# Transformer layer with two gated feed-forwards, matrix memory, convolution and gated embedding

A Trainium2 kernel in Tile, and a series of changes to it. Each change is traced through the code, then its result is given.

The kernel keeps 1024 prompt columns and 8 sample columns as feature-major tiles and splits the operands of its products into a high and a low float32r part, so that three matmuls make one product. Large products run through `pair` and `segment` as seven block products, whose weight combinations `wcomb` builds in seven tiles of a nine-slot ring with one buffer per tag. The second `ffn` streams hidden values through DRAM scratch and ends in `tail2`; then `gate`, `part` and `tile_end` form the gated embedding term, normalise it and store `y_prompt`. The tensor engine fills PSUM tiles from `unit_ps` and `aux`, the scalar and vector engines empty them, and most loads are issued on the sync queue. Tile derives waits from tile accesses, while `issue_after` only adds ordering edges to an instruction recorded earlier.

## The inputs

The reference program's inputs, by name, type and shape:

~~~text
x_prompt: float32 [1, 1024, 1024]
x_sample: float32 [8, 1, 1024]
p_prompt: float32 [1, 1, 1024, 256]
p_sample: float32 [1, 8, 1, 256]
state_C: float32 [1, 8, 4, 256, 256]
state_n: float32 [1, 8, 4, 256]
state_m: float32 [1, 8, 4]
state_conv: float32 [1, 8, 2, 1024]
w_in: float32 [1, 1024, 9224]
b_in: float32 [1, 9224]
m_norm_g: float32 [1, 4, 256]
w_a: float32 [1, 1024, 1024]
w_b: float32 [1, 1024, 1024]
conv_w: float32 [1, 3, 1024]
conv_b: float32 [1, 1024]
w_mix: float32 [1, 1024, 1024]
ffn1_wi: float32 [1, 1024, 5632]
ffn1_wo: float32 [1, 2816, 1024]
ffn2_wi: float32 [1, 1024, 5632]
ffn2_wo: float32 [1, 2816, 1024]
w_pg: float32 [1, 1024, 1024]
w_pp: float32 [1, 256, 1024]
ln_g: float32 [1, 4, 1024]
ln_b: float32 [1, 4, 1024]
~~~

## The kernel

This version passes the check below. Parts that the changes do not touch are left out, as marked.

~~~python
from contextlib import ExitStack, nullcontext
from functools import partial
import concourse.bass as bass
import concourse.tile as tile
from concourse import mybir
from concourse._compat import with_exitstack
F32 = mybir.dt.float32
R = mybir.dt.float32r
I32 = mybir.dt.int32
AF = mybir.ActivationFunctionType
OP = mybir.AluOpType
PSUM = bass.MemoryType.PSUM
D = 1024
NT = 1032
L = 1024
B = 8
H = 4
DH = 256
FF = 2816
NHID = FF // 128
Q0, K0, V0, O0, I0 = 0, 1024, 2048, 3072, 4096
CB0, CC0, CH0, GA0, GB0 = 4104, 5128, 6152, 7176, 8200
ALPHA = 2.0 ** 0.25
EPS = 1e-5
BLK = [(0, 384), (384, 384), (768, 264)]
HW = 516
BN = (256, 260)
BM = 260
BLK4 = [(i // 2 * HW + i % 2 * BN[0], BN[i % 2]) for i in range(4)]
BIG = 1e30
def F_(ap):
    return ap.bitcast(F32)
def ccol(c):
    return c // 4 * HW + c % 4 * 128
def v2(t):
    return t[:, 0:NT].rearrange("p (b n) -> p b n", n=HW)
def smp(t):
    return v2(t)[:, :, 512:516]
def half_cols(t):
    return slice(t * 516, t * 516 + 516)
def p24(t):
    return t.rearrange("p (b r) -> p b r", r=4)
@with_exitstack
def layer_kernel(ctx: ExitStack, tc: tile.TileContext, I, O):
    nc = tc.nc
    V, S, G, T, DQ = nc.vector, nc.scalar, nc.gpsimd, nc.tensor, nc.sync
    sb = ctx.enter_context(tc.tile_pool(name="sb", bufs=1))
    rawp = ctx.enter_context(tc.tile_pool(name="raw", bufs=3))
    tmpp = ctx.enter_context(tc.tile_pool(name="tmp", bufs=4))
    stp = ctx.enter_context(tc.tile_pool(name="st", bufs=4))
    psp = ctx.enter_context(tc.tile_pool(name="ps", bufs=1, space=PSUM))
    WN = ["w0", "w1", "w2", "w3", "cd"]
    def gen(i, dt=F32, n=NT):
        tag = f"a{i}" if isinstance(i, int) else i
        return sb.tile([128, 1024 if tag in WN else 4 * BM], dt, name=tag, tag=tag)[:, :1024 if tag in WN else n]
    WS = [f"w{i}" for i in range(6)]
    WX = ["e0", "e1", "cd"]
    RING = ["w0", "w1", "w2", "w3", "cd", "w4", "w5", "e0", "e1"]
    SR, SN = [], {}
    def sreg(dt=F32):
        t = sb.tile([128, 8 * BM], dt, name="sreg", tag="sreg")
        if dt == F32:
            SR[:] = [t]
            SN["v"] = [[t[:, i * HW + c:i * HW + c + n] for c, n in BLK4[:2]] for i in range(4)]
        return t
    def tmp(n=BM):
        return tmpp.tile([128, BM], F32, name="tmp", tag="tmp")[:, :n]
    NMM = 4
    def mm(n=512):
        return psp.tile([128, 512], F32, name="mm", tag="mm", bufs=NMM)[:, :n]
    def unit_ps(n=512):
        turn["n"] += 1
        return mm(n) if turn["n"] % 5 else psp.tile([128, 512], F32, name="pn", tag="pn", bufs=1)[:, :n]
    turn = {"n": 0}
    def aux(n=512):
        return psp.tile([128, 512], F32, name="aux", tag="aux", bufs=7 - NMM)[:, :n]
    ident = sb.tile([128, 128], F32, name="ident")
    maskb = sb.tile([128, 128], F32, name="maskb")
    onesm = sb.tile([128, 128], F32, name="onesm")
    ones = sb.tile([128, 1], F32, name="ones")
    mhalf = sb.tile([128, 1], F32, name="mhalf")
    zer = sb.tile([128, 1], F32, name="zer")
# ... lines 83 to 86 left out
    ji = tmpp.tile([128, 128], I32, name="ji", tag="tmp")
# ... lines 88 to 90 left out
    ring = {"slots": WS + WX, "i": 0}
    def slot():
        s = ring["slots"][ring["i"] % len(ring["slots"])]
        ring["i"] += 1
        return gen(s, R)
    def set_ring(slots):
        ring["slots"] = slots
        ring["i"] = 0
    def wload(src, k, n, dst=None, raw=None, eng=None):
        if raw is None:
            raw = rawp.tile([128, 512], F32, name="raw", tag="raw")[:, :k * n]
            DQ.dma_start(raw.rearrange("p (k n) -> p k n", n=n), src)
        s = slot() if dst is None else dst
        hi, lo = s[:, :k * n], s[:, 512:512 + k * n]
        S.copy(hi, raw)
        (eng or V).tensor_tensor(lo, raw, F_(hi), op=OP.subtract)
        return hi.rearrange("p (k n) -> p k n", n=n), lo.rearrange("p (k n) -> p k n", n=n)
    def wcol_src(w, c0, a):
        return w[a * 128:(a + 4) * 128, c0:c0 + 128].rearrange("(k p) n -> p k n", p=128)
    def wcol(w, c0, k0=0, k1=8, raws=()):
        out = []
        for i, a in enumerate(range(k0, k1, 4)):
            hi, lo = wload(wcol_src(w, c0, a), 4, 128, raw=raws[i] if raws else None)
            out += [(hi[:, j, :], lo[:, j, :]) for j in range(4)]
        return out
    def wrow(w, rows, half, dst=None):
        t = [wload(w[r:r + 128, half * 512:(half + 1) * 512].rearrange("p (k n) -> p k n", n=128), 4, 128,
                   gen(dst[i], R) if dst else None) for i, r in enumerate(rows)]
        return [[(hi[:, j, :], lo[:, j, :]) for hi, lo in t] for j in range(4)]
    def unit(ps, ws, xs, i0=0, n=None):
        n = len(ws) if n is None else n
        for i, ((wh, wl), (xh, xl)) in enumerate(zip(ws, xs), i0):
            T.matmul(ps, wh, xh, start=(i == 0), stop=False)
            T.matmul(ps, wh, xl, start=False, stop=False)
            last = T.matmul(ps, wl, xh, start=False, stop=(i == n - 1))
        return last.ins
    def cols(hs, ls, b, blk=BLK):
        c0, n = blk[b]
        return [(h[:, c0:c0 + n], l[:, c0:c0 + n]) for h, l in zip(hs, ls)]
    X = {"h": None, "l": None}
    def bs(t, b, blk=BLK):
        c0, n = blk[b]
        return t[:, c0:c0 + n]
    def proj(ws, b, blk=BLK):
        ps = mm(blk[b][1])
        unit(ps, ws, cols(X["h"], X["l"], b, blk))
        return ps
    def x7():
        return [[[None, None] for _ in range(8)] + [n] for n in BN]
    def xset(X7, j, q, slot_):
        t = gen(slot_, R, 4 * BM) if isinstance(slot_, (int, str)) else slot_
        X7[j][q] = t[:, :4 * X7[8]].rearrange("p (a n) -> p a n", n=X7[8])
    def xparts(X7, j, kp):
        t = X7[j][kp // 2]
        return t[:, 2 * (kp % 2)], t[:, 2 * (kp % 2) + 1]
    def xplain(X7, c, m):
        return xparts(X7, ((0, 1), (7, 6))[c // 2][m // 4], m % 4)
    def hilo(dst, src):
        order_["hi"] = S.copy(dst[0], src).ins
        order_["lo"] = V.tensor_tensor(dst[1], src, F_(dst[0]), op=OP.subtract).ins
    def xsplit(X7, rows, c):
        for m in range(8):
            hilo(xplain(X7, c, m), bs(rows[m], c, BLK4))
            order_.setdefault(("x", m), order_["hi"])
    def xsums(X7, rows, s, kp):
        b11, b12, b21, b22 = (bs(rows[kp + i], c, BLK4) for i in (0, 4) for c in (s, s + 2))
        t1, t2, t3, t4 = (tmp(X7[8]) for _ in range(4))
        V.tensor_tensor(t1, b12, b11, op=OP.subtract)
        G.tensor_tensor(t3, b22, b12, op=OP.subtract)
        V.tensor_tensor(t2, b22, t1, op=OP.subtract)
        G.tensor_tensor(t4, t2, b21, op=OP.subtract)
        for j, t in ((2, t2), (4, t1), (3, t4), (5, t3)):
            hilo(xparts(X7, j, kp), t)
    def late_sums(X7, rows, slots):
        tslot(X7, 0, slots[0])
        def piece(kp):
            if kp == 2:
                tslot(X7, 1, slots[1])
            xsums(X7, rows, 1, kp)
        beside.extend([partial(piece, kp)] for kp in range(4))
# ... lines 171 to 177 left out
    def wcomb(raws):
        lo_, up = raws
        g = lo_.shape[1]
        a11, a21, a12, a22 = lo_[:, :, 0:128], lo_[:, :, 128:256], up[:, :, 0:128], up[:, :, 128:256]
        def put(src):
            s = slot()
            hi, lo = (s[:, i * 512:i * 512 + g * 128].rearrange("p (k n) -> p k n", n=128) for i in range(2))
            S.copy(hi, src)
            V.tensor_tensor(lo, src, F_(hi), op=OP.subtract)
            return hi, lo
        def fresh():
            return rawp.tile([128, 512], F32, name="raw", tag="raw")[:, :g * 128].rearrange("p (k n) -> p k n", n=128)
        s1, s2, s3 = fresh(), fresh(), fresh()
        out = [put(a11)]
        V.tensor_tensor(s1, a21, a22, op=OP.add)
        G.tensor_tensor(s3, a11, a21, op=OP.subtract)
        out.append(put(a12))
        V.tensor_tensor(s2, s1, a11, op=OP.subtract)
        out.append(put(s2))
        out.append(put(a22))
        out.append(put(s1))
        s4 = fresh()
        G.tensor_tensor(s4, a12, s2, op=OP.subtract)
        out.append(put(s3))
        out.append(put(s4))
        return out
    xscr = tc.dram_tile([8, 128, NT], F32, name="xscr")
    rscr = tc.dram_tile([8, 128, NT], F32, name="rscr")
    def xtiles(c, slots):
        ts = [gen(i)[:, :D] for i in slots]
        xload(c, ts, 0, D)
        return ts
    def xload(c, ts, a, b):
        for i, st in enumerate(ts):
            DQ.dma_start(st[:, a:b], I["x_prompt"][0, (2 * c + i) * 128:(2 * c + i + 1) * 128, a:b])
    WARM = 3, 3
    def warm(n):
        ps = aux(128)
        for i in range(n):
            T.matmul(ps, ident, ident, start=True, stop=True)
    def xinput(c, ts, rows):
        c0 = BLK4[c][0]
        for m in range(0, 8, 2):
# ... lines 221 to 232 left out
    cbuf = sb.tile([128, 8, 16], F32, name="cbuf")
# ... lines 234 to 236 left out
    pc = sb.tile([128, 176], F32, name="pc")
# ... lines 238 to 252 left out
    def col(i):
        return pc[:, i:i + 1]
    def bcol(c0, m):
        return col(c0 // 128 + m) if c0 < 4096 else col(32 + (c0 - CB0) // 128 + m)
    def lng(l, m):
        return col(72 + l * 8 + m)
    def lnb(l, m):
        return col(104 + l * 8 + m)
    def cw(j, m):
        return col(136 + j * 8 + m)
    def cbias(m):
        return col(160 + m)
    def gn(i):
        return col(168 + i)
    NPL = 2
    SUM = G
    def ln_sum(s1, src, m, b, blk=BLK):
        if m == 1:
            SUM.tensor_tensor(s1, bs(src[0], b, blk), bs(src[1], b, blk), op=OP.add)
        elif m > 1:
            (V if m == 7 else SUM).tensor_tensor(s1, s1, bs(src[m], b, blk), op=OP.add)
    order_ = {}
    def ln_block(l, b, src, s1, s2, blk=BLK, rows=False):
        for _ in ln_halves(l, b, src, s1, s2, blk, rows):
            pass
    def ln_halves(l, b, src, s1, s2, blk=BLK, rows=False):
        n = blk[b][1]
        if b == 3 and l == 2:
# ... lines 281 to 324 left out
    def product(ps, w, xs, start, stop):
        for kp, (xh, xl) in enumerate(xs):
            wh, wl = (t[:, kp] for t in w)
            T.matmul(ps, wh, xh, start=start and kp == 0, stop=False, skip_group_check=True)
            T.matmul(ps, wh, xl, start=False, stop=False, skip_group_check=True)
            T.matmul(ps, wl, xh, start=False, stop=stop and kp == len(xs) - 1, skip_group_check=True)
    beside = []
    def pair(ws, XS, subs, out, first=False):
        live = {}
        def step(j, s):
            w = ws[j]
            xs = XS(j, s) if callable(XS) else [xparts(XS[s], j, kp) for kp in range(4)]
            P = live.setdefault(s, {})
# ... lines 338 to 342 left out
            elif j == 1:
                ps = aux(BN[s])
                product(ps, w, xs, True, True)
                out(0, s, lambda d: V.tensor_tensor(d, snap[0], ps, op=OP.add))
            elif j == 2:
                product(P["A"], w, xs, False, False)
                order_["snap"] = S.copy(snap[1], P["A"]).ins
            elif j == 3:
                ps = aux(BN[s])
                product(ps, w, xs, True, True)
                order_["snap"] = S.copy(snap[2], ps).ins
            elif j == 4:
                P["E"] = mm(BN[s])
                product(P["E"], w, xs, True, False)
                order_["snap"] = S.copy(snap[3], P["E"]).ins
            elif j == 5:
                A = P["A"]
                product(A, w, xs, False, True)
                out(1, s, lambda d: V.scalar_tensor_tensor(d, snap[2], -1.0, A, op0=OP.mult, op1=OP.add))
                out(1, s + 2, lambda d: V.tensor_tensor(d, snap[3], A, op=OP.add))
            else:
                E = P["E"]
                product(E, w, xs, False, True)
                out(0, s + 2, lambda d: V.tensor_tensor(d, snap[1], E, op=OP.add))
        for j, s in [(j, s) for js in ((0, 1), (2, 3, 4, 5, 6)) for s in subs for j in js] if first else \
                [(j, s) for j in range(7) for s in subs]:
            step(j, s)
            with tc.issue_after(order_["snap"]):
                for f in beside.pop(0) if beside else ():
                    f()
    def ffn(wi, wo, l, XS, enter, xlate, raws, sgs, RTs, res, groups, plains, tail, extra=None):
        hsum = tc.dram_tile([7, NHID // 2, 128, HW], F32, name=f"hsum{l}")
        hscr = tc.dram_tile([NHID, 128, NT], F32, name=f"hscr{l}")
        def hidden(k, ws, sg, first):
            def out(i, c, fn):
                d = bs(sg[i], c, BLK4)
                if k == 0:
                    fn(d)
                    S.activation(d, d, AF.Silu)
                else:
                    t = tmp(BN[c % 2])
                    fn(t)
                    V.scalar_tensor_tensor(d, d, 0.5, t, op0=OP.mult, op1=OP.mult)
            pair(ws, XS, (0, 1), out, first)
        def spill(p, sg):
            if 2 * p in tail_slots:
                for i in range(2):
                    DQ.dma_start(hscr[2 * p + i], sg[i])
                return
            h = slice(0, HW), slice(HW, NT)
            for j, i, c in ((0, 0, 0), (1, 1, 0), (6, 1, 1)):
                DQ.dma_start(hsum[j, p], sg[i][:, h[c]])
            for q in range(2):
                b11, b12, b21, b22 = (bs(sg[i], c, BLK4) for i in range(2) for c in (q, q + 2))
                t1, t2, t4 = (tmp(BN[q]) for _ in range(3))
                V.tensor_tensor(t1, b12, b11, op=OP.subtract)
                G.tensor_tensor(b12, b22, b12, op=OP.subtract)
                V.tensor_tensor(t2, b22, t1, op=OP.subtract)
                G.tensor_tensor(t4, t2, b21, op=OP.subtract)
                for j, t in ((4, t1), (2, t2), (3, t4)):
                    DQ.dma_start(bs(hsum[j, p], q, BLK4), t)
            DQ.dma_start(hsum[5, p], sg[0][:, h[1]])
        def wi_raw(p, k):
            i = 2 * p + k
            return wraw(wi, k * FF + p * 256, raws[2 * (i % 2):2 * (i % 2) + 2])
# ... lines 408 to 410 left out
        early = []
        def wearly(q, a, raw):
            order_["early"] = DQ.dma_start(raw.rearrange("p (k n) -> p k n", n=128), wcol_src(wi, q // 2 * FF + q % 2 * 128, a)).ins
            if a == 0:
                early.append([])
            early[q].append(raw)
        def halves(c):
            wp.extend(([], []))
            for a in (0, 4):
                for q in range(2):
                    with tc.issue_after(order_["x", a + 3]):
                        wp[q] += wcol(wi, q * 128, a, a + 4, raws=[early[q][a // 4]])
                    if a == 0:
                        first.append(unit_ps(BLK4[c][1]))
                    unit(first[q], wp[q][a:], [xplain(XS[c % 2], c, m) for m in range(a, a + 4)], a, 8)
            del early[:2]
        def plain(c):
            if early and not wp:
                halves(c)
            for k in range(2):
                for i in range(2):
                    if len(wp) < 4:
                        wp.append(wcol(wi, k * FF + i * 128, raws=early.pop(0) if early else ()))
                    if first:
                        ps = first.pop(0)
                    else:
                        ps = unit_ps(BLK4[c][1])
                        unit(ps, wp[2 * k + i], [xplain(XS[c % 2], c, m) for m in range(8)])
                    d = bs(sg[i], c, BLK4)
                    if k == 0:
                        S.activation(d, ps, AF.Silu)
                    else:
                        with tc.high_priority():
                            V.scalar_tensor_tensor(d, d, 0.5, ps, op0=OP.mult, op1=OP.mult)
                        DQ.dma_start(bs(hscr[i], c, BLK4), d)
        enter(plain, wearly)
        sreg()
        wr = wi_raw(1, 0)
        with tc.issue_after(order_["entered"]) if l else nullcontext():
            w0 = wcomb(wr)
            xlate()
        for p in range(1, NHID // 2):
            for k in range(2):
                w = w0 if p == 1 and k == 0 else wcomb(wi_raw(p, k))
                if k == 0 and p > 1:
                    sg = [gen(sgs[2 * ((p + 1) % 2) + i]) for i in range(2)]
                hidden(k, w, sg, p == 1 and k == 0)
            spill(p, sg)
        def split_load(t, src):
            hi, lo = t
            DQ.dma_start(F_(lo), src)
            S.copy(hi, F_(lo))
            V.tensor_tensor(lo, F_(lo), F_(hi), op=OP.subtract)
            return hi, lo
        RT = []
        for m in range(8):
            RT.append(gen(RTs[m]))
            DQ.dma_start(RT[m], res[m])
            S.activation(RT[m], RT[m], AF.Copy, scale=ALPHA)
        def segment(ps_, parts, n, i):
            g = len(ps_)
            rw = []
            for q in range(2):
                t = gen(raws[2 * (i % 2) + q])[:, :g * 256].rearrange("p (k n) -> p k n", n=256)
                DQ.dma_start(t, wo[ps_[0] * 256:(ps_[0] + g) * 256, n * 256:(n + 1) * 256].rearrange(
                    "(k t p) n -> t p k n", t=2, p=128)[q])
                rw.append(t)
            w = wcomb(rw)
            def add(i, c, ps, op=OP.add):
                r = bs(RT[2 * n + i], c, BLK4)
                with tc.high_priority():
                    V.tensor_tensor(r, r, ps, op=op)
            A, E = {}, {}
            for j, s in [(j, s) for j in range(7) for s in range(2)]:
                if j in (0, 4):
                    (E if j else A)[s] = unit_ps(BN[s])
                ps = (aux(BN[s]) if j % 2 and j < 5 else E[s] if j in (4, 6) else A[s])
                product(ps, w[j], [tuple(bs(u, s, BLK4) for u in parts[j, k]) for k in range(g)],
                        j not in (2, 5, 6), j not in (0, 2, 4))
# ... lines 490 to 497 left out
        for ps_, slots in groups:
            parts = {}
            for j in range(7):
                for k, p in enumerate(ps_):
                    t = gen(slots[j * len(ps_) + k], R)
                    parts[j, k] = split_load((t[:, 0:HW], t[:, HW:NT]), hsum[j, p])
            for n in range(4):
                segment(ps_, parts, n, i)
                i += 1
        hid = {}
        def ounit(js, w, m, b, blk=BLK):
            ps = unit_ps(blk[b][1])
            unit(ps, w, cols([hid[j][0] for j in js], [hid[j][1] for j in js], b, blk))
            r = bs(RT[m], b, blk)
            with tc.high_priority():
                V.tensor_tensor(r, r, ps, op=OP.add)
        for gi, rows_ in enumerate(plains):
            js = [j for j, _ in rows_]
            for j, ss in rows_:
                hid[j] = split_load([gen(x, R) for x in ss], hscr[j])
            rows = [j * 128 for j in js]
            if gi < len(plains) - 1:
                for half in range(2):
                    ws = wrow(wo, rows, half)
                    for q in range(4):
                        for b in range(3):
                            ounit(js, ws[q], half * 4 + q, b)
            else:
                if extra:
                    r = ring["slots"][ring["i"] % 9:] + ring["slots"][:ring["i"] % 9]
                    set_ring(r)
                    ws = wrow(wo, rows, 0, r[0:5] + extra[0:1]) + wrow(wo, rows, 1, extra[1:] + r[5:])
                else:
                    ws = wrow(wo, rows, 0) + wrow(wo, rows, 1)
                tail(RT, lambda m, b, blk: ounit(js, ws[m], m, b, blk))
    X1 = x7()
    rows1 = []
    def enter1(plain, wearly):
        ts = {0: [gen(i)[:, :D] for i in (16, 17)]}
        wt = [t[:, o:o + 512] for t in [gen(i) for i in (22, 10, 24)] for o in (0, 512)]
        wt += [rawp.tile([128, 512], F32, name="raw", tag="raw") for _ in range(2)]
        st = gen(18)[:, :D]
        DQ.dma_start(st[0:8], I["x_sample"][:, 0, :])
# ... lines 541 to 550 left out
        V.tensor_copy(xsv, ps[:, 0:64])
        rows1.extend(gen(i) for i in (19, 23, 32, 33, 11, 25, 34, 35))
        parts = {0: [(0, 0, 1), (1, 4, 5)], 2: [(7, 30, 31), (6, 26, 27)],
                 1: [(0, 2, 3), (1, 6, 7)], 3: [(7, None, None), (6, 28, 29)]}
        tslots = {2: [20, 21], 1: [8, 9], 3: [12, 13]}
        prev, sr = None, sreg(R)
        for c in (0, 2, 1, 3):
            if c:
                with tc.issue_after(order_["early"]):
                    ts[c] = xtiles(c, tslots[c])
            for j, *ss in parts[c]:
# ... lines 562 to 572 left out
    def tslot(X7, q, slots):
        for j, i in zip((2, 3, 4, 5), slots):
            xset(X7, j, q, i)
    def xlate1():
        tslot(X1[0], 0, (16, 20, 8, 12))
        tslot(X1[0], 1, (17, 21, 9, 13))
        for kp in range(4):
            xsums(X1[0], rows1, 0, kp)
        late_sums(X1[1], rows1, ((18, 22, 10, 24), (19, 23, 11, 25)))
# ... lines 582 to 585 left out
    RT1 = []
    def tail1(RT, last):
        RT1.extend(RT)
        RT1.append(last)
# ... lines 590 to 592 left out
    XP = x7()
# ... lines 594 to 611 left out
    def in_pair(c0):
        i = count["w"]
        count["w"] += 1
        return wcomb(wraw(w_in, c0, [praws[1 + (2 * i + q) % 3] for q in range(2)] if count["step"] == 0 else
                          praws[i % 2 * 2:i % 2 * 2 + 2]))
    nT = sb.tile([128, 2, 32], F32, name="nT")
# ... lines 618 to 633 left out
    eye8 = sb.tile([128, 64], F32, name="eye8")
    ji8 = tmpp.tile([128, 64], I32, name="ji8", tag="tmp")
    G.iota(ji8.rearrange("p (a b) -> p a b", b=8), pattern=[[1, 8], [-1, 8]], base=0, channel_multiplier=0)
    V.tensor_scalar(eye8, ji8, 0.0, None, op0=OP.is_equal)
    def sg(shape, name):
        return sb.tile(shape, F32, name=name)
# ... lines 640 to 648 left out
    def gate_weights():
        raw = rawp.tile([128, 64], F32, name="raw", tag="raw").rearrange("p (k n) -> p k n", n=8)
# ... lines 651 to 683 left out
        def z9(i):
            return z[:, i * 36:(i + 1) * 36]
        def z9v(i):
            return z9(i).rearrange("p (c k) -> p c k", k=4)
# ... lines 688 to 781 left out
    def conv_y(j, pre, y):
# ... lines 783 to 789 left out
        pl = stp.tile([128, 16], F32, name="st", tag="st")[:, 0:10]
# ... lines 791 to 798 left out
    def lin_store(dst, d, n, sm):
        for i in range(2):
            k = 2 * n + i
            if sm is not None:
                t = stp.tile([128, 16], F32, name="st", tag="st")[:, 0:8]
# ... lines 804 to 849 left out
    def conv(jj, w=None):
        pre_ = sg_pair()
        def out_c(i, c, fn):
            fn(bs(pre_[i], c, BLK4))
# ... lines 854 to 856 left out
        def out_h(i, c, fn):
            d, t = bs(pre_[i], c, BLK4), tmp(BN[c % 2])
            fn(t)
            V.scalar_tensor_tensor(d, t, bcol(CH0, 2 * jj + i), d, op0=OP.add, op1=OP.mult)
# ... lines 861 to 864 left out
        def out_b(i, c, fn):
            d, t = bs(y[i], c, BLK4), tmp(BN[c % 2])
            fn(t)
            V.scalar_tensor_tensor(d, t, bcol(CB0, 2 * jj + i), d, op0=OP.add, op1=OP.mult)
        pair(in_pair(CB0 + jj * 256), XP, (0, 1), out_b)
        for i in range(2):
            DQ.dma_start(yscr[2 * jj + i], y[i])
    def lin(dst, c0, n, fn_, scale=1.0, sm=None):
        d = sg_pair()
        def out(i, c, fn):
# ... lines 875 to 882 left out
    def val(h):
        d = lin(None, V0, h, AF.Identity)
        for c in range(8):
# ... lines 886 to 888 left out
            hi, lo = (tmpp.tile([128, BM], R, name="tmp", tag="tmp")[:, :256] for _ in range(2))
# ... lines 890 to 893 left out
        for i in range(2):
            vsm = stp.tile([128, 16], F32, name="st", tag="st")[:, 0:8]
# ... lines 896 to 910 left out
    def norm(num_, nr, n, em):
        st = stp.tile([128, 16], F32, name="st", tag="st").rearrange("p (i h) -> p i h", h=4)
        bn = stp.tile([128, 4 * 8], F32, name="bn", tag="bn", bufs=2).rearrange("p (h i) -> p h i", i=8)
# ... lines 914 to 935 left out
    PS = sb.tile([128, 128], R, name="ps_")
    def smp_load(i, t):
        DQ.dma_start(t[:, 0:64].rearrange("p (m b) -> p m b", b=8), smscr[i].rearrange("m p b -> p m b"))
        return t[:, 0:64].rearrange("p (h t b) -> p h t b", h=4, t=2)
# ... lines 940 to 965 left out
    def dec_query(h):
        e8 = eye8.rearrange("p (a b) -> p a b", b=8)
        for dt in range(2):
            V.tensor_tensor(dec["qd"][:, dt, :, 0:8], dec["q"][:, h, dt][:, None, :].to_broadcast([128, 8, 8]), e8,
                            op=OP.mult)
    def dec_load(n):
        h, s = divmod(n, 8)
        dec[n] = dec["cd"][n % 4].rearrange("p (t e) -> p t e", t=2)
        S.dma_start(dec[n], I["state_C"][0, s, h].rearrange("(t p) e -> p t e", p=128))
    def dec_value(n):
        S.dma_start(dec["vb"][n % 2], bass.AP(tensor=vscr.tensor, offset=vscr.offset + n * 256, ap=[[0, 128], [1, 256]]))
# ... lines 977 to 982 left out
    def dec_store(n):
        h, s = divmod(n, 8)
        S.dma_start(O["C_sample"][0, s, h].rearrange("(t p) e -> p t e", p=128), dec[n])
    def dec_product(n):
        h, s = divmod(n, 8)
        if s == 0:
            dec["pn"] = psp.tile([128, 512], F32, name="pn", tag="pn", bufs=1)
# ... lines 990 to 1004 left out
    def dec_norm(h):
        norm_end(*dec["norm"])
# ... lines 1007 to 1051 left out
    KH, KL, QH, QL = ((gen(i, R)[:, :D].rearrange("p (m n) -> p m n", n=128)) for i in r_[5:9])
    EP = gen(r_[0])[:, :D]
    S_ = sreg()
    num = S_[:, 0:NT].rearrange("p (h e) -> p h e", e=258)
    P = S_[:, NT:NT + 512]
    npc = S_[:, NT + 1024:NT + 1032]
    KC, QC, OC, VH, VL = ([None, None] for _ in range(5))
# ... lines 1059 to 1065 left out
    CX = [t.rearrange("p (h t e) -> p h t e", t=2, e=258)[:, i] for t in (gen(19), gen(33)) for i in range(2)]
    CSH, CSL = [], []
# ... lines 1068 to 1071 left out
    PHL = gen(22, R)[:, :D].rearrange("p (i h n) -> p i h n", i=2, n=128)
    def decay_rows(c):
        return EP[:, c % 2 * 512:c % 2 * 512 + 512]
# ... lines 1075 to 1082 left out
    YAS = {}
    def ya_new(t):
        YAS[t] = [tuple(gen((10, 0)[t] + 2 * h + i, R).rearrange("p (d n) -> p d n", n=516) for i in range(2))
                  for h in range(4)]
    def chunk(c):
# ... lines 1088 to 1099 left out
        PH, PL = PHL[:, 0], PHL[:, 1]
# ... lines 1101 to 1160 left out
    HB = BLK4[:2]
    YBT = {}
# ... lines 1163 to 1182 left out
    def wa_in(t, m):
        s = gen((18, 28, 23)[m % 3]).rearrange("p (d n) -> p d n", n=516)
        DQ.dma_start(s[:, 0], ascr[m][:, half_cols(t)])
        DQ.dma_start(s[:, 1], tbscr[m][:, half_cols(t)])
        return s, wcol(I["w_a"][0], m * 128)
    def wa_part(t, b, s, ws):
        ps = unit_ps(BN[b])
        unit(ps, ws, [tuple(bs(y[:, j % 2], b, HB) for y in YAS[t][j // 2]) for j in range(8)])
# ... lines 1191 to 1193 left out
    def wa_piece(m):
        s, ws = wa_in(0, m)
        for b in range(2):
            wa_part(0, b, s, ws)
        DQ.dma_start(yfscr[m][:, 0:516], s[:, 0])
# ... lines 1199 to 1205 left out
    def run(f):
        {"b": wb_piece, "y": yb_load, "a": lambda t, m: wa_piece(m)}[f[0]](*f[1:])
# ... lines 1208 to 1224 left out
    MHS, MLS = [17, 13, 15, 11, 19, 20, 21, 22], [16, 12, 14, 10, 31, 32, 33, 34]
    MH, ML = [gen(i, R) for i in MHS], [gen(i, R) for i in MLS]
    w_mix = I["w_mix"][0]
    r2 = []
    def mh_load(m):
        s = gen((29, 35)[m % 2])[:, :516]
        DQ.dma_start(s, yfscr[m][:, 0:516])
        hilo((MH[m][:, 0:516], ML[m][:, 0:516]), s)
    def r2_load(m):
        r2.append(gen((24, 25, 26, 27, 23, 35, 8, 9)[m]))
        DQ.dma_start(r2[m], x2scr[m])
# ... lines 1236 to 1259 left out
    def enter2(plain, _):
# ... lines 1261 to 1263 left out
        sums = gen(13, n=4 * BM)
        for i, b in enumerate((0, 2, 1, 3)):
            s1, s2 = (sums[:, k * BM:k * BM + BLK4[b][1]] for k in (2 * (i % 2), 2 * (i % 2) + 1))
            for m in range(8):
                ps = unit_ps(BLK4[b][1])
                unit(ps, w[m], cols(MH[K2:], ML[K2:], b, BLK4))
                r = bs(r2[m], b, BLK4)
                with tc.high_priority():
                    V.tensor_tensor(r, r, ps, op=OP.add)
                ln_sum(s1, r2, m, b, BLK4)
            ln_block(1, b, r2, s1, s2, BLK4, True)
            for j, *ss in parts[b]:
                for q in range(2):
                    xset(X2[b % 2], j, q, ss[q] if ss[q] is not None else sr[:, q * 4 * BM:(q + 1) * 4 * BM])
            xsplit(X2[b % 2], r2, b)
        order_["entered"] = order_["lo"]
        for c in (0, 2, 1, 3):
            plain(c)
        for m in range(8):
            DQ.dma_start(rscr[m], r2[m])
    def xlate2():
        tslot(X2[0], 0, (10, 12, 14, 18))
        tslot(X2[0], 1, (11, 13, 15, 30))
        for kp in range(4):
            xsums(X2[0], r2, 0, kp)
        late_sums(X2[1], r2, ((21, 22, 31, 32), (24, 25, 23, 35)))
    w_pg, w_pp = I["w_pg"][0], I["w_pp"][0]
    def wtok(w, k, n, dst, eng=None):
        hi, lo = wload(w[k * 128:(k + 1) * 128, n * 512:(n + 1) * 512].rearrange("p (k n) -> p k n", n=512),
                       1, 512, dst, eng=eng)
        return hi[:, 0, :], lo[:, 0, :]
    wg, wp = [None, [None]], [None, None]
    rest = []
    def early():
        r = ring["slots"][ring["i"] % 9:] + ring["slots"][:ring["i"] % 9]
        wg[0] = [wtok(w_pg, k, 0, gen(i, R)) for k, i in enumerate([34, 35, 26, 27, 28, 29] + r[0:2])]
        wg[1] = [wtok(w_pg, 0, 1, gen(r[2], R))]
        rest.extend(r[3:])
    set_ring(RING)
    def tail2(RT, last):
        X["h"] = [gen(i, R) for i in range(8)]
        X["l"] = [gen(i, R) for i in range(10, 18)]
        early()
        for b in range(4):
            s1, s2 = (SR[0][:, k * BM:k * BM + BLK4[b][1]] for k in (4 + 2 * (b % 2), 5 + 2 * (b % 2)))
            for m in range(8):
                last(m, b, BLK4)
                ln_sum(s1, RT, m, b, BLK4)
            norm = ln_halves(2, b, RT, s1, s2, BLK4)
            next(norm)
            if b < 2:
                next(norm, None)
            else:
                norms.append(norm)
    norms = []
    G2 = [((1, 2, 3), (0, 1, 6, 7, 2, 3, 28, 29, 33, 34, 10, 11, 24, 12, 13, 25, 14, 15, 31, 30, 32)),
          ((4, 5, 6), (35, 4, 5, 0, 1, 6, 7, 2, 3, 28, 29, 33, 34, 10, 11, 24, 12, 13, 25, 14, 15)),
          ((7, 8, 9), (30, 31, 32, 35, 4, 5, 0, 1, 6, 7, 2, 3, 28, 29, 33, 34, 10, 11, 12, 13, 25))]
    T2 = [[(0, (14, 15))], [(1, (30, 31)), (20, (32, 33)), (21, (24, 25))]]
    ffn(I["ffn2_wi"][0], I["ffn2_wo"][0], 2, X2, enter2, xlate2, [16, 17, 26, 27], [33, 34, 8, 9],
        (21, 22, 23, 18, 19, 20, 8, 9), rscr, G2, T2, tail2)
    wg[1] += [wtok(w_pg, k + 1, 1, gen(i, R), G) for k, i in enumerate(rest[0:6] + [30])]
    with tc.issue_after(order_["root"]):
        wp[0] = [wtok(w_pp, k, 0, gen(i, R)) for k, i in enumerate((24, 25))]
    LASTS = (4, 5)
    PB = (0, 1, 3)
    PN = tuple(BLK4[b][1] for b in PB)
    PTILES = tuple(((2 * b, 0), (2 * b + 1, 128)) for b in PB)
    YT = [None] * 3
    def pcols(t, a):
        return bs(t, PB[a], BLK4)
    def places(a, *ts):
        YT[a] = [t[:, i * PN[a]:(i + 1) * PN[a]] for t, n in ts for i in range(n)]
    def wslices(w, m):
        return [tuple(t[:, m % 4 * 128:m % 4 * 128 + 128] for t in u) for u in w[m // 4]]
    def gate(a, ms):
        for m in ms:
            pg = unit_ps(PN[a])
            order_["gate"] = unit(pg, wslices(wg, m), [(pcols(h, a), pcols(l, a)) for h, l in zip(X["h"], X["l"])])
            S.activation(YT[a][m], pg, AF.Sigmoid)
    places(0, (gen(31), 4), (gen(32), 4))
    def norm_step(i):
        with tc.issue_after(order_["gate"]):
            next(norms[i], None)
    gate(0, range(8))
    places(1, (gen(33, n=4 * BM), 4), (SR[0], 4))
    count["o"] = 0
    ys = cbuf.rearrange("p a b -> p (a b)")[:, 0:64].rearrange("p (m b) -> p m b", b=8)
    pT = {}
    praw = {}
    def pload(ti, n=128):
        t = praw[ti] = rawp.tile([128, 256], F32, name="raw", tag="raw")[:n]
        DQ.dma_start(t, I["p_prompt"][0, 0, ti * 128:ti * 128 + 128, :] if n == 128 else I["p_sample"][0, :, 0, :])
    def embedding_samples():
        pr = praw[8]
        ps = aux(16)
        for j in range(2):
            T.transpose(ps[:, j * 8:(j + 1) * 8], pr[:, j * 128:(j + 1) * 128], ident[:8, :8])
        hilo([PS[:, i * 16:i * 16 + 16] for i in range(2)], ps)
    def psamples(i, b, n):
        return F_(PS[:, i * 16:i * 16 + 16]).rearrange("p (j b) -> p j b", b=8)[:, :, b:b + n]
    def embedding(tis, dst):
        raws = [praw[ti] for ti in tis]
        ps = aux().rearrange("p (q j n) -> p q j n", q=2, j=2)
        for q in range(2):
            for j in range(2):
                T.transpose(ps[:, q, j], raws[q][:, j * 128:(j + 1) * 128], ident)
        for q in range(2):
            hilo(dst[q], ps[:, q])
    def embedding_block(a):
        t = gen(21 - a, R, 4 * PN[a]).rearrange("p (i j n) -> p i j n", i=2, j=2)
        pT[a] = t[:, 0], t[:, 1]
        embedding([ti for ti, _ in PTILES[a]], [[u[:, :, o:o + 128] for u in pT[a]] for _, o in PTILES[a]])
        for i in range(2 if a else 0):
            V.tensor_copy(pT[a][i][:, :, 256:260], psamples(i, 0, 4))
    def embedding_tile(ti, ts, o):
        pT["t", ti] = [t[:, o:o + 256].rearrange("p (j n) -> p j n", j=2) for t in ts]
        ps = aux(256)
        for j in range(2):
            T.transpose(ps[:, j * 128:(j + 1) * 128], praw[ti][:, j * 128:(j + 1) * 128], ident)
        hilo(pT["t", ti], ps.rearrange("p (j n) -> p j n", j=2))
# ... lines 1385 to 1391 left out
    def out_new(t=None):
        k = count["o"]
        count["o"] += 1
        return obufs[k % 2] if t is None else t, wkb.rearrange("p a b c -> p (a b c)")[:, k % 2 * 28:k % 2 * 28 + 28]
    def half(o, nt, c, w):
        return o[c // 512][:nt] if isinstance(o, list) else o[:nt, c:c + w]
    def tokens(o, st, srcs, n, nt):
        ps = aux()[:nt]
        for i, t in enumerate(srcs):
# ... lines 1401 to 1403 left out
        V.bn_stats(st[:nt, 6 * n:6 * n + 6], y)
    def finish(o, st, nt, w, dst, aside=False):
        st = st[:nt]
        V.bn_aggr(st[:, 24:26], st[:, 0:D // w * 6])
        V.tensor_scalar(st[:, 26:27], st[:, 25:26], EPS, None, op0=OP.add)
        G.tensor_tensor(st[:, 27:28], st[:, 26:27], mhalf[:nt], op=OP.pow)
        if aside:
            y = o[:nt]
            V.scalar_tensor_tensor(st[:, 26:27], st[:, 24:25], -1.0, st[:, 27:28], op0=OP.mult, op1=OP.mult)
            S.activation(y, y, AF.Identity, scale=st[:, 27:28], bias=st[:, 26:27])
            G.tensor_tensor(y, y, gB[:nt], op=OP.mult)
            G.tensor_tensor(y, y, bB[:nt], op=OP.add)
            DQ.dma_start(dst, y)
            return
        if w == 512 and nt == 128:
            w = D
        for c in range(0, D, w):
            y, g = half(o, nt, c, w), gB[:nt, c:c + w]
            V.scalar_tensor_tensor(y, y, st[:, 24:25], g, op0=OP.subtract, op1=OP.mult)
        for i, c in enumerate(range(0, D, w)):
            y, b = half(o, nt, c, w), bB[:nt, c:c + w]
            V.scalar_tensor_tensor(y, y, st[:, 27:28], b, op0=OP.mult, op1=OP.add)
            (DQ, S)[i % 2].dma_start(dst[:, c:c + w], y)
    def prompt(ti):
        return O["y_prompt"][0, ti * 128:(ti + 1) * 128, :]
    def part(a):
        for m in range(8):
            pp = unit_ps(PN[a])
            unit(pp, wslices(wp, m), [tuple(t[:, j] for t in pT[a]) for j in range(2)])
            x, y = tmp(PN[a]), YT[a][m]
            G.tensor_tensor(x, F_(pcols(X["h"][m], a)), F_(pcols(X["l"][m], a)), op=OP.add)
            V.tensor_tensor(y, y, pp, op=OP.mult)
            V.scalar_tensor_tensor(y, x, ALPHA, y, op0=OP.mult, op1=OP.add)
            if a:
                G.tensor_copy(ys[:, m, 4 * a - 4:4 * a], y[:, 256:260])
        outs = [out_new() for _ in range(2)]
        for n in range(2):
            for (o, st), (_, c) in zip(outs, PTILES[a]):
                tokens(o, st, [YT[a][m][:, c:c + 128] for m in range(4 * n, 4 * n + 4)], n, 128)
        for (o, st), (ti, _) in zip(outs, PTILES[a]):
            finish(o, st, 128, 512, prompt(ti), ti == 7)
    def tcols(t, ti):
        return t[:, ccol(ti):ccol(ti) + 128]
    def tile_gate(ti, o):
        for n in range(2):
            pg = unit_ps()
            unit(pg, [(tcols(h, ti), tcols(l, ti)) for h, l in zip(X["h"], X["l"])], wg[n])
            S.activation(o[:, n * 512:(n + 1) * 512], pg, AF.Sigmoid)
    def tile_x(ti, xb):
        for m in range(8):
            G.tensor_tensor(xb[:, m * 128:(m + 1) * 128], F_(tcols(X["h"][m], ti)), F_(tcols(X["l"][m], ti)), op=OP.add)
        return xb
    def tile_end(ti, o, st, xb, w):
        for n in range(D // w):
            px = aux(w)
            for i in range(w // 128):
                T.transpose(px[:, i * 128:(i + 1) * 128], xb[:, n * w + i * 128:n * w + (i + 1) * 128], ident)
            pp = unit_ps(w)
            c = n * w % 512
            unit(pp, [tuple(t[:, j] for t in pT["t", ti]) for j in range(2)],
                 [tuple(t[:, c:c + w] for t in u) for u in wp[n * w // 512]])
            y = o[:, n * w:(n + 1) * w]
            V.tensor_tensor(y, y, pp, op=OP.mult)
            V.scalar_tensor_tensor(y, px, ALPHA, y, op0=OP.mult, op1=OP.add)
            V.bn_stats(st[:, 6 * n:6 * n + 6], y)
        finish(o, st, 128, w, prompt(ti))
    pload(8, 8)
    pload(0)
    pload(1)
    norm_step(0)
    norm_step(1)
    gate(1, range(3))
    norm_step(1)
    gate(1, range(3, 4))
    embedding_samples()
    embedding_block(0)
    with tc.issue_after(order_["hi"]):
        wp[1] = [wtok(w_pp, k, 1, gen(i, R)) for k, i in enumerate((22, 23))]
    gB, bB = gen(8)[:, :D], gen(9)[:, :D]
    for t, nm in ((gB, "ln_g"), (bB, "ln_b")):
        src = I[nm][0, 3]
        DQ.dma_start(t, bass.AP(tensor=src.tensor, offset=src.offset, ap=[[0, 128], [1, D]]))
    obufs = [gen(18)[:, :D], gen(19)[:, :D]]
    gate(1, range(4, 8))
    part(0)
    pload(LASTS[0])
    pload(2)
    pload(3)
    o4, x4 = gen(31)[:, :D], gen(32)[:, :D]
    tile_gate(LASTS[0], o4)
    t = gen(21, R)
    embedding_tile(LASTS[0], (t[:, 0:256], t[:, 256:512]), 0)
    embedding_block(1)
    tile_end(LASTS[0], *out_new(o4), tile_x(LASTS[0], x4), 512)
    for ti in (6, 7, LASTS[1]):
        pload(ti)
    part(1)
    a31, a32 = gen(31), gen(32)
    places(2, (a31, 2), (a32, 2), (SR[0][:, D:D + 1040], 4))
    gate(2, range(4))
    embedding_rest()
    gate(2, range(4, 8))
    o6, x6 = SR[0][:, 0:D], gen(33)[:, :D]
    tile_x(LASTS[1], x6)
    part(2)
    o, st = [t[:, 520:1032] for t in (a31, a32)], out_new()[1]
    for n in range(2):
        tokens(o, st, [ys[:, m] for m in range(4 * n, 4 * n + 4)], n, 8)
    finish(o, st, 8, 512, O["y_sample"][:, 0, :])
    tile_gate(LASTS[1], o6)
    tile_end(LASTS[1], *out_new(o6), x6, 256)
_INS = ["x_prompt", "x_sample", "p_prompt", "p_sample", "state_C", "state_n", "state_m", "state_conv", "w_in", "b_in",
        "m_norm_g", "w_a", "w_b", "conv_w", "conv_b", "w_mix", "ffn1_wi", "ffn1_wo", "ffn2_wi", "ffn2_wo", "w_pg",
        "w_pp", "ln_g", "ln_b"]
_OUTS = [("y_prompt", (1, 1024, 1024)), ("y_sample", (8, 1, 1024)), ("C_prompt", (1, 1, 4, 256, 256)),
         ("n_prompt", (1, 1, 4, 256)), ("m_prompt", (1, 1, 4)), ("conv_prompt", (1, 1, 2, 1024)),
         ("C_sample", (1, 8, 4, 256, 256)), ("n_sample", (1, 8, 4, 256)), ("m_sample", (1, 8, 4)),
         ("conv_sample", (1, 8, 2, 1024))]
def kernel(**inputs):
# ... lines 1523 to 1529 left out
    for name in _INS:
        a = _np.ascontiguousarray(inputs[name])
        arrays[f"in_{name}_dram"] = a
        ins[name] = nc.dram_tensor(f"in_{name}_dram", a.shape, _mybir.dt.from_np(a.dtype), kind="ExternalInput").ap()
    for i, (name, shape) in enumerate(_OUTS):
        outs[name] = nc.dram_tensor(f"out_{i}_dram", shape, F32, kind="ExternalOutput").ap()
# ... lines 1536 to 1540 left out
~~~

## The check

Each version is built for the chip and then run in the instruction-level simulator with its race detector on. The run must end, and the outputs must be finite and agree with the reference within bounds. A version can fail by a data race (a PSUM bank conflict among them), a semaphore race, a deadlock, NaN or inf, wrong values, a read of memory that it has not written, or a refusal by the build. The simulator fills memory that was never written with NaN and refuses most reads of bytes that still belong to an earlier tile. Tile gives a tile its slot at its first write; tiles of one tag take their slots in the order in which the code first writes them, while other ready work may be reordered; a deadlock over slots is found when the kernel is built.

## Change 1, to the kernel above

This one passes the check and is taken as given; some later changes start from it.

~~~diff
--- before.py
+++ after.py
@@ -117,6 +117,34 @@
         t = [wload(w[r:r + 128, half * 512:(half + 1) * 512].rearrange("p (k n) -> p k n", n=128), 4, 128,
                    gen(dst[i], R) if dst else None) for i, r in enumerate(rows)]
         return [[(hi[:, j, :], lo[:, j, :]) for hi, lo in t] for j in range(4)]
+    def split_load(t, src):
+        hi, lo = t
+        DQ.dma_start(F_(lo), src)
+        return split_here(t)
+    def split_here(t):
+        hi, lo = t
+        S.copy(hi, F_(lo))
+        V.tensor_tensor(lo, F_(lo), F_(hi), op=OP.subtract)
+        return hi, lo
+    ahead = {"src": [], "live": {}}
+    def ahead_load(i):
+        s = ahead["live"][i] = slot()
+        DQ.dma_start(F_(s[:, 512:1024]), ahead["src"][i])
+    def ahead_split(i):
+        s = ahead["live"].pop(i)
+        split_here((s[:, 0:512], s[:, 512:1024]))
+        DQ.dma_start(ahead["to"][i], F_(s[:, 0:1024]))
+    def ahead_all(srcs, steps):
+        ahead["src"][:] = srcs
+        ahead["to"] = tc.dram_tile([len(srcs), 128, 1024], F32, name="wscr")
+        beside.extend([] for _ in range(steps))
+        for i in range(len(srcs)):
+            at = i * (steps - 8) // len(srcs)
+            beside[at].append(partial(ahead_load, i))
+            beside[at + 6].append(partial(ahead_split, i))
+    def ready(i, t):
+        DQ.dma_start(F_(t[:, 0:1024]), ahead["to"][i])
+        return t[:, 0:512], t[:, 512:1024]
     def unit(ps, ws, xs, i0=0, n=None):
         n = len(ws) if n is None else n
         for i, ((wh, wl), (xh, xl)) in enumerate(zip(ws, xs), i0):
~~~

## Change 2, on top of change 1

~~~diff
--- before.py
+++ after.py
@@ -398,7 +398,7 @@
             with tc.issue_after(order_["snap"]):
                 for f in beside.pop(0) if beside else ():
                     f()
-    def ffn(wi, wo, l, XS, enter, xlate, raws, sgs, RTs, res, groups, plains, tail, extra=None):
+    def ffn(wi, wo, l, XS, enter, xlate, raws, sgs, RTs, res, groups, plains, tail, extra=None, aside=()):
         hsum = tc.dram_tile([7, NHID // 2, 128, HW], F32, name=f"hsum{l}")
         hscr = tc.dram_tile([NHID, 128, NT], F32, name=f"hscr{l}")
         def hidden(k, ws, sg, first):
@@ -479,17 +479,14 @@
             xlate()
         for p in range(1, NHID // 2):
             for k in range(2):
+                if p == 2 and k == 0 and aside:
+                    last = [j * 128 for j, _ in plains[-1]]
+                    ahead_all(aside + [wo[r:r + 128, h * 512:(h + 1) * 512] for h in range(2) for r in last], 14 * 18)
                 w = w0 if p == 1 and k == 0 else wcomb(wi_raw(p, k))
                 if k == 0 and p > 1:
                     sg = [gen(sgs[2 * ((p + 1) % 2) + i]) for i in range(2)]
                 hidden(k, w, sg, p == 1 and k == 0)
             spill(p, sg)
-        def split_load(t, src):
-            hi, lo = t
-            DQ.dma_start(F_(lo), src)
-            S.copy(hi, F_(lo))
-            V.tensor_tensor(lo, F_(lo), F_(hi), op=OP.subtract)
-            return hi, lo
         RT = []
         for m in range(8):
             RT.append(gen(RTs[m]))
@@ -556,7 +553,10 @@
                     set_ring(r)
                     ws = wrow(wo, rows, 0, r[0:5] + extra[0:1]) + wrow(wo, rows, 1, extra[1:] + r[5:])
                 else:
-                    ws = wrow(wo, rows, 0) + wrow(wo, rows, 1)
+                    n = len(rows)
+                    t = [[u.rearrange("p (k n) -> p k n", n=128) for u in ready(len(aside) + i, slot())]
+                         for i in range(2 * n)]
+                    ws = [[(hi[:, j], lo[:, j]) for hi, lo in t[h * n:h * n + n]] for h in range(2) for j in range(4)]
                 tail(RT, lambda m, b, blk: ounit(js, ws[m], m, b, blk))
     X1 = x7()
     rows1 = []
@@ -1316,10 +1316,10 @@
             xsums(X2[0], r2, 0, kp)
         late_sums(X2[1], r2, ((21, 22, 31, 32), (24, 25, 23, 35)))
     w_pg, w_pp = I["w_pg"][0], I["w_pp"][0]
-    def wtok(w, k, n, dst, eng=None):
-        hi, lo = wload(w[k * 128:(k + 1) * 128, n * 512:(n + 1) * 512].rearrange("p (k n) -> p k n", n=512),
-                       1, 512, dst, eng=eng)
-        return hi[:, 0, :], lo[:, 0, :]
+    PARTS = [(w, k, n) for n in range(2) for w, kk in ((w_pg, 8), (w_pp, 2)) for k in range(kk)]
+    aside = [w[k * 128:(k + 1) * 128, n * 512:(n + 1) * 512] for w, k, n in PARTS]
+    def wtok(w, k, n, dst):
+        return ready(10 * n + (8 if w is w_pp else 0) + k, dst)
     wg, wp = [None, [None]], [None, None]
     rest = []
     def early():
@@ -1349,8 +1349,8 @@
           ((7, 8, 9), (30, 31, 32, 35, 4, 5, 0, 1, 6, 7, 2, 3, 28, 29, 33, 34, 10, 11, 12, 13, 25))]
     T2 = [[(0, (14, 15))], [(1, (30, 31)), (20, (32, 33)), (21, (24, 25))]]
     ffn(I["ffn2_wi"][0], I["ffn2_wo"][0], 2, X2, enter2, xlate2, [16, 17, 26, 27], [33, 34, 8, 9],
-        (21, 22, 23, 18, 19, 20, 8, 9), rscr, G2, T2, tail2)
-    wg[1] += [wtok(w_pg, k + 1, 1, gen(i, R), G) for k, i in enumerate(rest[0:6] + [30])]
+        (21, 22, 23, 18, 19, 20, 8, 9), rscr, G2, T2, tail2, aside=aside)
+    wg[1] += [wtok(w_pg, k + 1, 1, gen(i, R)) for k, i in enumerate(rest[0:6] + [30])]
     with tc.issue_after(order_["root"]):
         wp[0] = [wtok(w_pp, k, 0, gen(i, R)) for k, i in enumerate((24, 25))]
     LASTS = (4, 5)
@@ -1364,16 +1364,24 @@
         YT[a] = [t[:, i * PN[a]:(i + 1) * PN[a]] for t, n in ts for i in range(n)]
     def wslices(w, m):
         return [tuple(t[:, m % 4 * 128:m % 4 * 128 + 128] for t in u) for u in w[m // 4]]
-    def gate(a, ms):
+    def gate(a, ms, raw=False):
         for m in ms:
             pg = unit_ps(PN[a])
             order_["gate"] = unit(pg, wslices(wg, m), [(pcols(h, a), pcols(l, a)) for h, l in zip(X["h"], X["l"])])
-            S.activation(YT[a][m], pg, AF.Sigmoid)
+            if raw:
+                S.copy(YT[a][m], pg)
+            else:
+                with tc.issue_after(order_["root"]):
+                    S.activation(YT[a][m], pg, AF.Sigmoid)
+    def gate_end(a, ms):
+        with tc.issue_after(order_["root"]):
+            for m in ms:
+                S.activation(YT[a][m], YT[a][m], AF.Sigmoid)
     places(0, (gen(31), 4), (gen(32), 4))
     def norm_step(i):
         with tc.issue_after(order_["gate"]):
             next(norms[i], None)
-    gate(0, range(8))
+    gate(0, range(8), True)
     places(1, (gen(33, n=4 * BM), 4), (SR[0], 4))
     count["o"] = 0
     ys = cbuf.rearrange("p a b -> p (a b)")[:, 0:64].rearrange("p (m b) -> p m b", b=8)
@@ -1472,8 +1480,8 @@
             finish(o, st, 128, 512, prompt(ti), ti == 7)
     def tcols(t, ti):
         return t[:, ccol(ti):ccol(ti) + 128]
-    def tile_gate(ti, o):
-        for n in range(2):
+    def tile_gate(ti, o, ns=(0, 1)):
+        for n in ns:
             pg = unit_ps()
             unit(pg, [(tcols(h, ti), tcols(l, ti)) for h, l in zip(X["h"], X["l"])], wg[n])
             S.activation(o[:, n * 512:(n + 1) * 512], pg, AF.Sigmoid)
@@ -1500,8 +1508,10 @@
     pload(1)
     norm_step(0)
     norm_step(1)
-    gate(1, range(3))
+    gate(1, range(3), True)
     norm_step(1)
+    gate_end(0, range(8))
+    gate_end(1, range(3))
     gate(1, range(3, 4))
     embedding_samples()
     embedding_block(0)
@@ -1518,10 +1528,11 @@
     pload(2)
     pload(3)
     o4, x4 = gen(31)[:, :D], gen(32)[:, :D]
-    tile_gate(LASTS[0], o4)
+    tile_gate(LASTS[0], o4, (0,))
     t = gen(21, R)
     embedding_tile(LASTS[0], (t[:, 0:256], t[:, 256:512]), 0)
     embedding_block(1)
+    tile_gate(LASTS[0], o4, (1,))
     tile_end(LASTS[0], *out_new(o4), tile_x(LASTS[0], x4), 512)
     for ti in (6, 7, LASTS[1]):
         pload(ti)
~~~

The change splits the gate, projection and last output weights into `wscr` during the second `ffn` for `ready` to reload, delays some sigmoids through `gate_end`, and divides one `tile_gate` call. Two things are to be checked: whether each `slot()` taken by `ahead_load` can be released without waiting on a later `wcomb` tile, and whether each index given to `ready` names the block stored there.

At `p == 2` `ahead_all` receives 20 blocks from `aside`, six output blocks and `14 * 18` = 252 steps. The four pieces of `late_sums` went in the first pair's 14 steps, so `beside` is empty. Loads stand at `i * 244 // 26`, nine or ten steps apart; each split follows its load by six steps, the last at step 240. Between a load and its split come no other load and one `wcomb` at most, which is seven takes of a nine-slot ring. A load itself follows its pair's seven takes and at most one load, so the tile it replaces is older and its readers are already traced. Every slot wait points backwards.

`PARTS` stores `w_pg` at `10 * n + k` and `w_pp` at `10 * n + 8 + k`, which is the index `wtok` passes. Output blocks lie half by half from 20 on, and `t[h * n:h * n + n]` picks them so.

`gate_end(0, range(8))` and `gate_end(1, range(3))` give the raw slices their single sigmoid before `part(0)`; slices 3 to 7 of `YT[1]` get theirs in `gate`.

Verdict: it passes the check.

Result: the version passed the check.

## Change 3, on top of change 2

~~~diff
--- before.py
+++ after.py
@@ -1381,7 +1381,7 @@
     def norm_step(i):
         with tc.issue_after(order_["gate"]):
             next(norms[i], None)
-    gate(0, range(8), True)
+    gate(0, range(8))
     places(1, (gen(33, n=4 * BM), 4), (SR[0], 4))
     count["o"] = 0
     ys = cbuf.rearrange("p a b -> p (a b)")[:, 0:64].rearrange("p (m b) -> p m b", b=8)
~~~

The change drops the `True` argument from `gate(0, range(8))`, so that call writes `YT[0]` with the sigmoid activation instead of a plain copy. Two things are to be checked: whether every slice of `YT[0]` passes through `AF.Sigmoid` exactly once before `part(0)` reads it, and whether the `order_["root"]` named at that call is an instruction that can finish before those activations.

`raw` defaults to `False`, so `gate(0, range(8))` runs `S.activation(YT[a][m], pg, AF.Sigmoid)` for m = 0 to 7, and each slice of `YT[0]` holds a finished gate. The version it starts from calls `gate_end(0, range(8))` after the last `norm_step(1)`, and the diff leaves that line standing. It runs `S.activation(YT[a][m], YT[a][m], AF.Sigmoid)` in place on the same eight slices, ordered after the first write because the bytes are the same. Each slice therefore passes the sigmoid twice. A logit of 0 becomes 0.622 instead of 0.5, and every gate is squeezed into 0.5 to 0.731.

`order_["root"]` is already named by the `with` around `wp[0]`, so it is an instruction recorded before this call. The edge points backwards, can be met, and changes no value.

`part(0)` multiplies these slices by `pp`. `PB[0]` is block 0, columns 0 to 255, and `PTILES[0]` sends them to prompt tiles 0 and 1, so rows 0 to 255 of `y_prompt` come from wrong gates.

Verdict: it gives wrong values.

Result: the version gave wrong values.

~~~text
output 0 (1, 1024, 1024): relative error 4.788e-02 (under 2e-2 is asked for); farthest at (0, 99, 625): 0.2001056969165802 for -0.559222400188446
output 1 (8, 1, 1024): relative error 1.269e-06 (under 2e-2 is asked for); farthest at (3, 0, 469): -0.7354910969734192 for -0.735484778881073
output 2 (1, 1, 4, 256, 256): relative error 3.024e-06 (under 2e-2 is asked for); farthest at (0, 0, 1, 230, 21): -0.4025881588459015 for -0.402591347694397
output 3 (1, 1, 4, 256): relative error 2.973e-06 (under 2e-2 is asked for); farthest at (0, 0, 2, 60): 0.2053024023771286 for 0.20530374348163605
output 4 (1, 1, 4): relative error 7.788e-07 (under 2e-2 is asked for); farthest at (0, 0, 3): 4.298120498657227 for 4.298117160797119
[cut]
~~~

## Change 4, on top of change 1

~~~diff
--- before.py
+++ after.py
@@ -484,12 +484,6 @@
                     sg = [gen(sgs[2 * ((p + 1) % 2) + i]) for i in range(2)]
                 hidden(k, w, sg, p == 1 and k == 0)
             spill(p, sg)
-        def split_load(t, src):
-            hi, lo = t
-            DQ.dma_start(F_(lo), src)
-            S.copy(hi, F_(lo))
-            V.tensor_tensor(lo, F_(lo), F_(hi), op=OP.subtract)
-            return hi, lo
         RT = []
         for m in range(8):
             RT.append(gen(RTs[m]))
@@ -1364,16 +1358,24 @@
         YT[a] = [t[:, i * PN[a]:(i + 1) * PN[a]] for t, n in ts for i in range(n)]
     def wslices(w, m):
         return [tuple(t[:, m % 4 * 128:m % 4 * 128 + 128] for t in u) for u in w[m // 4]]
-    def gate(a, ms):
+    def gate(a, ms, raw=False):
         for m in ms:
             pg = unit_ps(PN[a])
             order_["gate"] = unit(pg, wslices(wg, m), [(pcols(h, a), pcols(l, a)) for h, l in zip(X["h"], X["l"])])
-            S.activation(YT[a][m], pg, AF.Sigmoid)
+            if raw:
+                S.copy(YT[a][m], pg)
+            else:
+                with tc.issue_after(order_["root"]):
+                    S.activation(YT[a][m], pg, AF.Sigmoid)
+    def gate_end(a, ms):
+        with tc.issue_after(order_["root"]):
+            for m in ms:
+                S.activation(YT[a][m], YT[a][m], AF.Sigmoid)
     places(0, (gen(31), 4), (gen(32), 4))
     def norm_step(i):
         with tc.issue_after(order_["gate"]):
             next(norms[i], None)
-    gate(0, range(8))
+    gate(0, range(8), True)
     places(1, (gen(33, n=4 * BM), 4), (SR[0], 4))
     count["o"] = 0
     ys = cbuf.rearrange("p a b -> p (a b)")[:, 0:64].rearrange("p (m b) -> p m b", b=8)
~~~

The change removes the local `split_load` from `ffn`, adds a `raw` option to `gate` and a `gate_end` function, and passes `True` to `gate(0, range(8))`. Two things are to be checked: whether `split_load` calls in `ffn` reach an equivalent outer function, and whether every slice of `YT[0]` has passed through `AF.Sigmoid` exactly once when `part(0)` multiplies it by `pp`.

The calls in `ffn` are `split_load((t[:, 0:HW], t[:, HW:NT]), hsum[j, p])` and `split_load([gen(x, R) for x in ss], hscr[j])`. Without the local definition the name reaches the one in `layer_kernel`, which issues `DQ.dma_start(F_(lo), src)` and, through `split_here`, the same `S.copy` and subtraction. It returns the same pair, so this place holds.

`gate(0, range(8), True)` takes the branch `S.copy(YT[a][m], pg)`, so the eight slices in `gen(31)` and `gen(32)` hold bare logits. The diff writes the sigmoid for stored slices as the body of `gate_end`, and no line calls `gate_end`. The statements from that call to `part(0)` that issue instructions are `norm_step`, `embedding_samples`, `embedding_block(0)`, loads, and three `gate(1, ...)` calls, whose sigmoids write `YT[1]` in `gen(33)` and `SR[0]`. `part(0)` then runs `V.tensor_tensor(y, y, pp, op=OP.mult)` on the logits.

A logit can be negative or exceed 1, while a gate lies between 0 and 1. Block 0 is columns 0 to 255, so rows 0 to 255 of `y_prompt` are normalised from an ungated product.

Verdict: it gives wrong values.

Result: the version gave wrong values.

~~~text
output 0 (1, 1024, 1024): relative error 2.146e-01 (under 2e-2 is asked for); farthest at (0, 127, 488): 5.290948867797852 for 0.539152979850769
output 1 (8, 1, 1024): relative error 1.269e-06 (under 2e-2 is asked for); farthest at (3, 0, 469): -0.7354910969734192 for -0.735484778881073
output 2 (1, 1, 4, 256, 256): relative error 3.024e-06 (under 2e-2 is asked for); farthest at (0, 0, 1, 230, 21): -0.4025881588459015 for -0.402591347694397
output 3 (1, 1, 4, 256): relative error 2.973e-06 (under 2e-2 is asked for); farthest at (0, 0, 2, 60): 0.2053024023771286 for 0.20530374348163605
output 4 (1, 1, 4): relative error 7.788e-07 (under 2e-2 is asked for); farthest at (0, 0, 3): 4.298120498657227 for 4.298117160797119
[cut]
~~~
